# A change to a kernel

A Trainium2 kernel in raw Bass. Each change is traced through the code before it is run; then its result is given, and at the end why.

## The inputs

From the reference program:

~~~python
D_MODEL = 1024
BATCH = 1
SEQ = 256
DEPTH = 1
GRID_W = 64
CTX_LEN = 256
D_MIX = D_MODEL
D_FOURIER = D_MIX // 4
FOURIER_GROUPS = 4
D_FG = D_FOURIER // FOURIER_GROUPS
HEAD_DIM = 64
NA_HEADS = (D_MIX // 2) // HEAD_DIM
D_NA = NA_HEADS * HEAD_DIM
D_CONV = D_MIX - D_FOURIER - D_NA
CONV_WIDTH = 3
D_IN_PROJ = D_FOURIER + 3 * D_NA + 3 * D_CONV
NA_KH = 8
NA_KW = 16
NA_QB = 16
NA_KB = 32
N_GROUPS = 4
EXPERTS_PER_GROUP = 8
N_EXPERTS = N_GROUPS * EXPERTS_PER_GROUP
TOP_K = 2
D_EXPERT = 512
EPS = 1e-6
NEG_INF = -1e30
DEPTH_2 = 2
N_MIXERS = 4
D_FF = 2816
NORM_EPS = 1e-6
GN_EPS = 1e-5
ROPE_THETA = 10000.0
Q_BLOCK = 128
NEG_INF_2 = -1e30
A_HEADS = 16
A_HEAD_DIM = 64
A_PATTERNS = ((128, 1), (512, 4), (2048, 16))
A_GROUPS = len(A_PATTERNS)
A_WIDTH = A_GROUPS * A_HEADS * A_HEAD_DIM
B_HEADS = 16
B_NOPE = 64
B_ROPE = 32
B_QK = B_NOPE + B_ROPE
B_VDIM = 64
B_Q_RANK = 384
B_KV_RANK = 256
C_HEADS = 8
C_KDIM = 128
C_VDIM = 256
C_CHUNK = 128
D_WIDTH = 1024
LRU_C = 8.0
def setup_inputs(seed=0):
    out = dict(first_inputs(seed))
    for name, value in second_inputs(seed + 1).items():
        if name != "x":
            out[name + "_2"] = value
    return out
def setup_inputs(seed=0):
    import zlib
    import numpy as np
    out = dict(_drawn_inputs(seed))
    spreads = {}
    factors = {'rpb': 8.0,
     'b_rg': 8.0,
     'b_re': 5.021,
     'a_q_gain_2': 6.367,
     'a_k_gain_2': 6.363,
     'b_q_a_gain_2': 7.284,
     'b_kv_a_gain_2': 4.251,
     'b_q_gain_2': 8.0,
     'b_k_gain_2': 7.244}
    for name, (base, spread) in spreads.items():
        noise = np.random.default_rng([zlib.crc32(name.encode()), seed]).standard_normal(out[name].shape)
        drawn = base * np.exp(spread * noise) if base else spread * noise
        out[name] = __import__('jax').numpy.asarray(drawn.astype(out[name].dtype))
    for name, factor in factors.items():
        out[name] = (out[name] * factor).astype(out[name].dtype)
    return out
~~~

## The kernel

This version passes the check below. Parts that the changes do not touch are left out, as marked.

~~~python
import math
from contextlib import ExitStack
import numpy as np
import concourse.bass as bass
from concourse import mybir
ALU = mybir.AluOpType
ACT = mybir.ActivationFunctionType
AX = mybir.AxisListType
f32 = mybir.dt.float32
f32r = mybir.dt.float32r
i32 = mybir.dt.int32
D = 1024
KT = D // 128
T = 256
# ... lines 15 to 39 left out
EXPERTS, N_GROUPS = 32, 4
EPG = EXPERTS // N_GROUPS
CAP = 64
PAIR_STEPS = EXPERTS // 2
ROUNDS = T // CAP
# ... lines 45 to 54 left out
def keep_warm(e, M, bank, count):
    for _ in range(count):
        e.matmul(M.PS[:, bank, 0:128], M.ID[:], M.ID[:], start=True, stop=True)
# ... lines 58 to 71 left out
def norm_and_transpose(nc, M, n, kind, banks, late):
# ... lines 73 to 79 left out
    def turn(n4):
        t, q, _ = halves(n4)
        if n:
            e.wait_ge(M.x_ready, 4 * n + n4 + 1)
        elif n4 == 0:
            e.wait_ge(M.moe.fin, 1)
# ... lines 86 to 103 left out
    def square_of_sum(which, t):
        a.wait_ge(M.moe.fin, 1 if which == 0 else 2 + t)
# ... lines 106 to 136 left out
    def pool():
# ... lines 138 to 143 left out
        for t in range(NT):
# ... lines 145 to 152 left out
            if kind == "latent":
                for q, width in enumerate((B_QR, B_KVR)):
                    p.tensor_scalar(M.RSQ[:, 2 * t + q:2 * t + q + 1], r, width ** -0.5, None, ALU.mult).then_inc(M.rows_made, 1)
    def dve():
        if n == 0:
            late.first_low()
            for k in range(KT // 2):
                low(k)
            v.wait_ge(M.mix.cx_in, 32)
            for t in range(NT):
                v.tensor_tensor(M.XNF[:, t], X[:, t], M.NFR, ALU.mult).then_inc(M.moe.fin, 1)
            for k in range(KT // 2, KT):
                low(k)
            late.second_low()
            return
        for n4 in range(3):
            M.add[n - 1](n4)
        late.low()
        for k in range(KT // 2):
            low(k)
        M.add[n - 1](3)
        if between:
            late.second_low()
        for k in range(KT // 2, KT):
            low(k)
        if not between:
            late.second_low()
    def pe():
        for n4 in range(2 if n else 0, 3):
            turn(n4)
# ... lines 183 to 193 left out
def ffn(nc, M, n_norm, f, w_in, w_out, raw_free):
# ... lines 195 to 229 left out
    def act():
# ... lines 231 to 240 left out
        def chunk(j, i, further=True):
            silu(j, i)
            if further:
# ... lines 244 to 253 left out
        chunk(0, FF_TWICE - 1, further=False)
        M.after(n_norm).first_high()
        silu(1, FF_TWICE - 1)
    def dve():
        def dn_low(j, i):
            v.wait_ge(s.dn_hi[j], i + (u0 + 1))
            v.tensor_tensor(dn(M.LO, j), dn(M.RAW, j), dn(M.HI, j).bitcast(f32),
                            ALU.subtract).then_inc(s.dn_lo[j], 1)
        def hidden(j, i, first=False):
            v.wait_ge(s.gu_used[j], i + (u0 + 2))
            if first:
                v.wait_ge(M.row_out, f + 2)
            v.tensor_tensor(halved(M.GS[:, j]), FIRST if first else halved(GU[j]),
                            M.ROW.unsqueeze(1).broadcast_to([128, 2, T]), ALU.mult).then_inc(s.gs_done[j], 1)
            v.wait_ge(s.silu[j], i + (u0 + 1))
            v.wait_ge(s.dn_used[j], i + (u0 + 1))
            v.tensor_tensor(M.H[:, j], M.SG[:, j], M.GS[:, j, T:2 * T], ALU.mult).then_inc(s.h_done[j], 1)
            v.wait_ge(s.hh_done[j], i + (u0 + 1))
            v.tensor_tensor(M.HL[:, j], M.H[:, j], M.HH[:, j].bitcast(f32), ALU.subtract).then_inc(s.hl_done[j], 1)
        def chunk(j, i, first=False, further=True):
            hidden(j, i, first=first)
            if further:
                gu_low(j, i + 1)
            dn_low(1 - j, i + j)
        dn_low(0, 0)
        chunk(0, 0, first=True)
        if f == 0:
            v.wait_ge(M.mix.rs, 10)
            v.wait_ge(M.turned, 4)
            v.wait_ge(M.moe.fin, 3)
            for t in range(NT):
                v.tensor_scalar(X[:, t], M.XNF[:, t], M.RSB[:, t:t + 1], None, ALU.mult).then_inc(M.x_ready, 2)
        with v.Fori(1, FF_TWICE - 1) as i:
            chunk(1, i - 1)
            chunk(0, i)
        chunk(1, FF_TWICE - 2)
        chunk(0, FF_TWICE - 1, further=False)
        M.after(n_norm).first_low()
        hidden(1, FF_TWICE - 1)
    def add(n4):
        t, _, cols = halves(n4)
# ... lines 295 to 298 left out
    def pe():
# ... lines 300 to 304 left out
        def gate_up(j, i, first=False, between=None):
            e.wait_ge(s.gu_lo[j], i + (u0 + 2))
            e.wait_ge(s.gs_done[j], i + (u0 + 1))
            def both(k, low):
                for q in range(2):
                    for n, (w, x) in enumerate([(M.HI, XL)] if low else [(M.HI, XH), (M.LO, XH)]):
# ... lines 311 to 314 left out
            for q in range(0 if first else 2):
                for k in range(KT):
                    for n, (w, x) in enumerate([(M.HI, XH), (M.HI, XL), (M.LO, XH)]):
# ... lines 318 to 322 left out
        def down(j, i, first=False, last=False):
            e.wait_ge(s.dn_lo[j], i + (u0 + 2))
            e.wait_ge(s.hh_done[j] if last else s.hl_done[j], i + (u0 + 1))
            for n4 in range(4):
                t, _, cols = halves(n4)
                for n, (h, w) in enumerate([(M.HH, M.HI), (M.HH, M.LO), (M.HL, M.HI)]):
# ... lines 329 to 351 left out
def dilated(nc, M, n_norm, w_in, w_out, raw_free):
# ... lines 353 to 392 left out
    def project(i, j, q, t, ks=range(KT), first=False, between=None):
# ... lines 394 to 399 left out
        def each(k, low):
            for n, (x, w) in enumerate([(M.XL, M.HI)] if low else [(M.XH, M.HI), (M.XH, M.LO)]):
# ... lines 402 to 405 left out
        for k in () if first else ks:
            for n, (x, w) in enumerate([(M.XL, M.HI), (M.XH, M.LO), (M.XH, M.HI)]):
# ... lines 408 to 429 left out
    def inverse_rms(i, j, q):
        cols = slice(12 * q, 12 * q + 12)
        p.wait_ge(s.nr, i * 28 + (14 * j + 7 * q + 2))
        p.sem_inc(M.passed, 1)
# ... lines 434 to 490 left out
    def shifted(i, j, t):
        for h in range(2):
            v.wait_ge(t_.sc_full, softmax_of(i, j, t, h if t == 0 else 1) + 1)
            v.sem_inc(M.passed, 1)
# ... lines 495 to 511 left out
    def turn_weights(i, j, f):
# ... lines 513 to 515 left out
        for h in range(2):
# ... lines 517 to 519 left out
            for at, (col, _, _) in enumerate(blocks(f)):
# ... lines 521 to 528 left out
    def weighted(i, j, f):
# ... lines 530 to 533 left out
        for at, (_, kt, g) in enumerate(blocks(f)):
# ... lines 535 to 568 left out
        for (lo, hi), wait, sem in ((EARLY, raw_free[0], s.w_in[0]), (LATE, raw_free[1], M.late_in)):
# ... lines 570 to 572 left out
        for wait in raw_free:
# ... lines 574 to 645 left out
    def dve():
        def body(i, j, bi, bj, following, first=False):
            if not first:
                shifted(bi, bj, 0)
            low(i, j, 1)
            if not first:
                divided(bi, bj, 0)
                shifted(bi, bj, 1)
                divided(bi, bj, 1)
            square_sums(i, j, 0)
            if first:
                low(i, j, 2)
            rope_norm(i, j, 0)
            if not first:
                low(i, j, 2)
            square_sums(i, j, 1)
            rope_norm(i, j, 1)
            if following:
                low(*following, 0)
            else:
                low_out(0)
            if not first:
                output_low(bi, bj)
        body(0, 0, 0, 0, (0, 1), first=True)
        body(0, 1, 0, 0, (1, 0))
        with v.Fori(1, LAST) as i:
            body(i, 0, i - 1, 1, (i, 1))
            body(i, 1, i, 0, (i + 1, 0))
        body(LAST, 0, LAST - 1, 1, (LAST, 1))
        body(LAST, 1, LAST, 0, None)
        for t in range(NT):
            shifted(LAST, 1, t)
            divided(LAST, 1, t)
        for r in range(3):
            low_out(1, r, r + 1)
        M.after(n_norm).first_low()
    M.add.append(lambda n4: add_output(M, s, v, n4, PS[:, n4, :]))
    M.y_done.append((s.y_done, 4))
    def pe():
# ... lines 685 to 708 left out
        def out(n, ks):
            q, t = divmod(n, 2)
            for k in ks:
                tokens = slice(128 * t, 128 * t + 128)
                if k < SPLIT_ROWS:
                    at = slice(D * (k % 3) + 512 * q, D * (k % 3) + 512 * q + 512)
                    for c, (o, w) in enumerate([(OTH, M.HI), (OTH, M.LO), (OTL, M.HI)]):
# ... lines 716 to 770 left out
def add_output(M, s, v, n4, y):
    t, _, cols = halves(n4)
    v.wait_ge(s.y_done, n4 + 1)
    v.tensor_tensor(M.X[:, t, cols], y, M.X[:, t, cols], ALU.add).then_inc(M.x_ready, 1)
def latent(nc, M, n_norm, w_in, w_q_up, w_kv_up, w_out, raw_free):
# ... lines 776 to 891 left out
    def inverse_rms(m):
        p.wait_ge(s.nr, summed(m))
        p.sem_inc(M.passed, 1)
# ... lines 895 to 930 left out
    def shifted(m):
        for h in range(2):
            if m:
                v.wait_ge(t_.pt_full, FILLS + 2 * (m - 1) + h + 1)
            for t in range(NT):
                v.wait_ge(t_.sc_full, softmax_of(m, h, 1) + 1)
                v.sem_inc(M.passed, 1)
# ... lines 938 to 953 left out
    def turn_weights(m):
        for h in range(2):
# ... lines 956 to 960 left out
            for n, (t, col) in enumerate(((0, 0), (1, 0), (1, 128))):
# ... lines 962 to 969 left out
    def weighted(m):
        e.wait_ge(t_.o_free, OUTS + m)
        e.wait_ge(t_.pt_done, FILLS + 2 * m + 2)
        for n, (t, kt) in enumerate(((0, 0), (1, 0), (1, 1))):
# ... lines 974 to 996 left out
        for (lo, hi), wait, sem in ((EARLY, raw_free[0], s.w_in[0]), (LATE, raw_free[1], M.late_in)):
            wait(sp, 0)
            sp.dma_start(down_chunk(M.RAW, 0)[:, lo:hi], w_in_v[:, 0, lo:hi]).then_inc(sem, 16)
        for wait in raw_free:
# ... lines 1001 to 1010 left out
    def act():
        for t in range(NT):
            a.wait_ge(s.c_full, t + 1)
            a.wait_ge(M.rows_made, M.rows_before[n_norm] + 2 * t + 2)
            for q, n in enumerate((B_QR, B_KVR)):
# ... lines 1016 to 1054 left out
    def dve():
        n = Chain(v, s.nr)
        for t in range(NT):
            v.wait_ge(s.c_rs, t + 1)
            n.add(v.tensor_scalar(KPE[:, t], PS[:, 2 * t + 1, B_KVR:B_KVR + B_ROPE], M.RS[:, t:t + 1], None, ALU.mult))
            for q, (lo, hi) in enumerate(((0, B_QR), (B_QR, B_QR + B_KVR))):
                v.tensor_scalar(C[:, t, lo:hi], PS[:, 2 * t + q, 0:hi - lo], M.RSB[:, 2 * t + q:2 * t + q + 1],
                                M.RS[:, t:t + 1], ALU.mult, ALU.mult).then_inc(s.cn, 1)
        key_tables(n)
        rotate(0)
        square_sums(0)
        scale(0)
        rotate(1)
        square_sums(1)
        for n in range(PAIRS):
            if n + 1 < PAIRS:
                scale(n + 1)
            shifted(n)
            if n >= 2:
                output_low(n - 2)
            if n + 2 < PAIRS:
                rotate(n + 2)
            divided(n, 0)
            divided(n, 1)
            if n + 2 < PAIRS:
                square_sums(n + 2)
            if 1 <= n <= SPLIT_ROWS:
                row_low(n - 1)
        M.after(n_norm).first_low()
    M.add.append(lambda n4: add_output(M, s, v, n4, YB[n4]))
    M.y_done.append((s.y_done, 4))
    def pe():
        for c in range(2):
            e.wait_ge(s.w_lo[c], MIX_LOADS + 1)
            for t in range(NT):
                if (c, t) == (0, 0):
                    def each(k, low):
                        for q, (lo, hi) in enumerate(COLS):
                            for n, (x, w) in enumerate([(M.XL, M.HI)] if low else [(M.XH, M.HI), (M.XH, M.LO)]):
# ... lines 1094 to 1099 left out
                for q, (lo, hi) in enumerate(COLS):
                    for kk in range(KH):
                        k = KH * c + kk
                        for n, (x, w) in enumerate([(M.XL, M.HI), (M.XH, M.LO), (M.XH, M.HI)]):
# ... lines 1104 to 1108 left out
        keep_warm(e, M, 5, 8)
# ... lines 1110 to 1117 left out
        def out(n, ks):
            q, t = divmod(n, 2)
            for k in ks:
                e.wait_ge(t_.o_free, OUTS + k + 1)
                tokens, cols = slice(128 * t, 128 * t + 128), slice(512 * q, 512 * q + 512)
                if k < SPLIT_ROWS:
                    e.wait_ge(s.w_lo[0], MIX_LOADS + 2 + k)
                    for c, (o, w) in enumerate([(M.XH, M.HI), (M.XH, M.LO), (M.XL, M.HI)]):
# ... lines 1126 to 1132 left out
        keep_warm(e, M, 5, 9)
# ... lines 1134 to 1175 left out
def rope_tables(nc, M):
# ... lines 1177 to 1183 left out
    def dve():
        n = Chain(v, s.ch)
        v.wait_ge(M.small_in, M.n_small)
        n.add(v.tensor_copy(M.POSF[:], M.POS[:]))
        n.wait()
        for t in range(NT):
            n.add(v.tensor_scalar(ANG[:, t], M.FREQ[:], M.POSF[:, t:t + 1], None, ALU.mult))
        n.wait()
        for which, quarter in enumerate((0.0, 0.25)):
            tr, cs = TURNS[:, which], CS[:, which]
            n.add(v.tensor_scalar(tr, ANG[:], 1 / two_pi, quarter, ALU.mult, ALU.add))
            n.wait()
            n.add(v.tensor_scalar(tr, tr, magic, None, ALU.add))
            n.wait()
            n.add(v.tensor_scalar(tr, tr, magic, None, ALU.subtract))
            n.wait()
            n.add(v.scalar_tensor_tensor(cs, tr, -c1, ANG[:], ALU.mult, ALU.add))
            n.wait()
            n.add(v.scalar_tensor_tensor(cs, tr, -c2, cs, ALU.mult, ALU.add))
            n.wait()
            n.add(v.tensor_scalar(cs, cs, quarter * two_pi, 3.1415925, ALU.add, ALU.min))
            n.wait()
            n.add(v.tensor_scalar(cs, cs, -3.1415925, None, ALU.max))
            n.wait()
        v.sem_inc(s.reduced, 1)
        v.wait_ge(s.sines, 1)
        n = Chain(v, s.ch, n.n)
        for t in range(NT):
            for q in range(2):
                for sin_lo, sin_hi, fl, g0, w, tab_c, tab_s in (
                        (0, 1, 0, 0, 32, M.ROPE_A[:, t, 0, q], M.ROPE_A[:, t, 1, q]),
                        (0, 1, 32, 64, 16, M.ROPE_B[:, t, q, B_NOPE:B_QK], M.ROPE_B[:, t, q, B_QK:])):
                    gains = M.HG[:, 160 * q:160 * q + 160]
                    g1 = gains[:, 0:32] if w == 32 else gains[:, 128:144]
                    g2 = gains[:, 32:64] if w == 32 else gains[:, 144:160]
                    cos, sin = CS[:, 1, t, fl:fl + w], CS[:, 0, t, fl:fl + w]
                    n.add(v.tensor_tensor(tab_c[:, 0:w], g1, cos, ALU.mult))
                    n.add(v.tensor_tensor(tab_c[:, w:2 * w], g2, cos, ALU.mult))
                    n.add(v.scalar_tensor_tensor(tab_s[:, 0:w], g2, -1.0, sin, ALU.mult, ALU.mult))
                    n.add(v.tensor_tensor(tab_s[:, w:2 * w], g1, sin, ALU.mult))
            n.add(v.tensor_tensor(M.ROPE_B[:, t, 0, 0:B_NOPE], M.HG[:, 64:128], M.HG[:, 224:288], ALU.mult))
        n.wait()
# ... lines 1226 to 1304 left out
def first_mixer(nc, M, A, rope_act, rope_dve):
# ... lines 1306 to 1317 left out
    def uses():
        order = [(0, 0), (1, 0), (0, 1), (1, 1)]
        order += [(c, side) for c in range(2, len(CHUNKS)) for side in range(2 if CHUNKS[c][1] == "v" else 1)]
        for n, (c, side) in enumerate(order):
            yield n, c, CHUNKS[c][1], CHUNKS[c][2], side
    USES = list(uses())
    assert len(USES) == N_USES
    LAST_USE = {c: n for n, c, *_ in USES}
# ... lines 1326 to 1336 left out
    def sync():
        sp.dma_start(M.CRAW[:], A["conditions"]).then_inc(s.c_in, 16)
        for to, what in ((M.POS, A["positions"]), (M.FREQ, A["freq"]), (M.HG, A["head_gains"]), (M.ID, A["identity"]), (M.GC, A["gains"])):
# ... lines 1340 to 1347 left out
        sp.dma_start(M.MASK[:, 0:1504], A["constants"]).then_inc(M.small2, 16)
        sp.dma_start(M.WF, A["w_fourier"].rearrange("(k p) n -> p k n", p=128)).then_inc(M.small2, 16)
        sp.dma_start(M.WR, A["w_router"].rearrange("(k p) n -> p k n", p=128)).then_inc(M.small2, 16)
        sp.dma_start(M.BR[0:1], A["b_router"]).then_inc(M.small2, 16)
# ... lines 1352 to 1369 left out
    def pool():
# ... lines 1371 to 1382 left out
        for g0 in range(KT):
            p.dma_start(M.N2[16 * g0:16 * g0 + 16], A["gains"][:, GC_N2 + g0:GC_N2 + g0 + 1]
                        .rearrange("(p k) a -> p (k a)", k=KT), allow_slow_non_contiguous=True).then_inc(M.moe.rows_in, 16)
        for g, first, dst in ((1, 2, M.SH2), (2, 0, M.MSC[:, 2])):
            p.wait_ge(M.ada.mr, 4 * g + 4)
            for half in range(2):
                row = 32 * (first + half)
                p.dma_start(dst[64 * half:64 * half + 64], M.MR[row:row + 1, g, :]).then_inc(M.moe.rows_in, 16)
        p.wait_ge(M.moe.rows_in, 16 * 12)
        p.wait_ge(s.ch, 6)
        p.dma_start(M.GC[:, GC_N1:GC_N1 + KT], A["norm_final"][0:1].rearrange("a (k p) -> p (a k)", p=128),
                    allow_slow_non_contiguous=True).then_inc(M.moe.rows_in, 16)
        p.wait_ge(M.moe.rows_in, 16 * 13)
        p.tensor_tensor(M.GC[:, 0:KT], M.GC[:, 0:KT], M.GC[:, GC_N1:GC_N1 + KT], ALU.mult).then_inc(M.rows_made, 1)
    def act():
# ... lines 1398 to 1423 left out
        def use_out(n):
            _, c, kind, at_, side = USES[n]
# ... lines 1426 to 1483 left out
    def dve():
# ... lines 1485 to 1532 left out
        def sum_rows(count):
            for _ in range(count):
# ... lines 1535 to 1570 left out
        r = Chain(v, M.moe.rt)
        v.wait_ge(M.moe.rows_in, 16 * 12)
# ... lines 1573 to 1575 left out
        v.wait_ge(M.small2, 64)
# ... lines 1577 to 1580 left out
        v.wait_ge(M.moe.lg_full, 1)
        r.add(v.tensor_tensor(M.BROW[0:1], PS[0:1, 7, 0:N_GROUPS + EXPERTS], M.BR[0:1], ALU.add))
        v.wait_ge(M.moe.lg_full, 2)
        r.add(v.tensor_copy(M.BALL, PS[:, 7, 64:64 + N_GROUPS + EXPERTS]))
        for n4 in range(4):
# ... lines 1586 to 1598 left out
    def pe():
# ... lines 1600 to 1618 left out
        keep_warm(e, M, 5, 18)
        def use_half(n, m):
            _, c, kind, at_, side = USES[n]
# ... lines 1622 to 1626 left out
            for k in range(KT):
                if m == 0 and n in (0, 2):
                    e.wait_ge(s.xl, KT * side + k + 1)
                for q, (w, x) in enumerate([(hi, xh), (hi, xl), (lo, xh)]):
# ... lines 1631 to 1667 left out
        def fourier_channels():
            e.wait_ge(M.small2, 64)
# ... lines 1670 to 1675 left out
        def fourier_positions():
            e.wait_ge(s.fo_done, 2)
            for kc in range(2):
                for n, (t, q) in enumerate([(0, 0), (0, 1), (1, 0), (1, 1)]):
# ... lines 1680 to 1693 left out
        def router_row():
            e.wait_ge(M.small2, 64)
# ... lines 1696 to 1698 left out
            mm.then_inc(M.moe.lg_full, 1)
        def router_bias():
            e.wait_ge(M.moe.rt, 5)
            e.matmul(PS[:, 7, 64:64 + NL], M.ONES[0:1, :], M.BROW[0:1], start=True, stop=True).then_inc(M.moe.lg_full, 1)
# ... lines 1703 to 1707 left out
        def router(t):
# ... lines 1709 to 1713 left out
            mm.then_inc(M.moe.lg_full, 1)
# ... lines 1715 to 1749 left out
        for n4 in range(4):
            t, q = divmod(n4, 2)
            for at, k in enumerate((2, 3, 4, 5, 0, 1, 6, 7)):
# ... lines 1753 to 1770 left out
            if n4 == 2:
                e.wait_ge(s.xu, 4)
                e.wait_ge(M.moe.rt, 6)
# ... lines 1774 to 1781 left out
        keep_warm(e, M, 4, 19)
    return sync, act, pool, dve, pe
def experts(nc, M, A):
    e, a, v, sp, p, s = nc.tensor, nc.scalar, nc.vector, nc.sync, nc.gpsimd, M.moe
# ... lines 1786 to 1796 left out
    RING_IN = [(M.rope.reduced, 1)] + [(sem, 0) for sem in M.steps.w_in] + [(M.ada.mt, 3)] + \
# ... lines 1798 to 1817 left out
    def passes(first, end):
        s = M.steps
# ... lines 1820 to 1825 left out
        def load(g, m, n):
            to, loaded, _ = place(n, m)
# ... lines 1828 to 1831 left out
        def step_loads(i, q, r, done=0):
            for m in range(done, LOADS):
                n = LOADS * (PAIR_STEPS * r + q) + m
# ... lines 1835 to 1839 left out
        def sync():
            if first == 0:
                for m in range(LOADS):
# ... lines 1843 to 1851 left out
                    if m == 8:
                        sp.wait_ge(M.mix.gb_done, 4)
                        sp.wait_ge(M.moe.rows_in, 16 * 12)
# ... lines 1855 to 1865 left out
            for r in range(first // PAIR_STEPS, end // PAIR_STEPS):
                with sp.Fori(0 if r else 1, PAIR_STEPS // 4) as i:
# ... lines 1868 to 1895 left out
        def act():
            def body(it, par, further=True):
                silu(it)
                if further:
                    gathered(it + 1, 0)
                turned(it, par)
                if further:
# ... lines 1903 to 1912 left out
            body(end - 1, 1, further=False)
# ... lines 1914 to 1922 left out
        def accumulate(it, bank=lambda c: c % 2):
            for c in range(4):
                v.wait_ge(s.sc_full, it * 4 + (c + 1))
                xs = M.X[:, c // 2, 512 * (c % 2):512 * (c % 2) + 512]
                v.tensor_tensor(xs, PS[:, bank(c), :], xs, ALU.add).then_inc(s.acc, 1)
# ... lines 1928 to 1945 left out
        def accumulate_last(it):
            for n in range(4):
# ... lines 1948 to 1950 left out
                v.tensor_tensor(xs, PS[:, t, :], xs, ALU.add).then_inc(s.acc, 1)
        def dve():
            def body(it, par, starting=False, further=True):
                hidden(it)
                if not starting:
                    accumulate(it - 1)
                if further:
                    v.wait_ge(s.cm_full, it + 1)
                    hot(it + 2, par)
                y_out(it, par)
            hot(first, 0)
            hot(first + 1, 1)
            if first == 0:
                counts()
            v.wait_ge(M.mix.gb_done, 4)
            body(first, 0, starting=True)
            with v.Fori(first // 2, end // 2 - 2) as i:
                body(i * 2 + 1, 1)
                body(i * 2 + 2, 0)
            body(end - 3, 1)
            body(end - 2, 0, further=False)
            left = None if first else any_left(v)
            hidden(end - 1)
            accumulate(end - 2, bank=lambda c: 2 + c)
            y_out_last(end - 1, 1)
            accumulate_last(end - 1)
            v.wait_ge(s.acc, 4 * end)
            return left
# ... lines 1979 to 1996 left out
        def gate_up(i, q4):
            it = i * 4 + q4
            at_least(e, s.h_done, it)
            if not isinstance(it, int) or it > 1:
                e.wait_ge(s.acc, it * 4 - 4)
# ... lines 2002 to 2011 left out
        def scatter_ahead(it, par):
            e.wait_ge(s.yl_done, it + (1 + extra))
            for c in range(4):
                for n, y in enumerate((YSH, YSL)):
# ... lines 2016 to 2018 left out
        def scatter_last(it, par):
            for n in range(4):
# ... lines 2021 to 2023 left out
                if n >= 2:
                    e.wait_ge(s.acc, it * 4 + (n - 1))
                for part, y in enumerate((YSH, YSL)):
# ... lines 2027 to 2029 left out
        def scatter(it, par):
            e.wait_ge(s.yl_done, it + (1 + extra))
            for c in range(4):
                if c >= 2:
                    e.wait_ge(s.acc, it * 4 + (c - 1))
                for n, y in enumerate((YSH, YSL)):
# ... lines 2036 to 2081 left out
        def pe():
            gather(first, 0)
            gate_up(first // 4, 0)
            gather(first + 1, 1)
            turn(first, 0)
            if first:
                e.wait_ge(s.yl_done, first + extra)
            down_product(first // 4, 0)
            def steps_from(i, ns):
                for n in ns:
                    it = i * 4 + n
                    gate_up(i, n)
                    gather(it + 1, 1 - n % 2)
                    turn(it, n % 2)
                    scatter(it - 1, 1 - n % 2)
                    down_product(i, n)
            if first == 0:
                steps_from(0, range(1, 5))
            with e.Fori(first // 4 or 1, end // 4 - 1) as i:
                steps_from(i, range(1, 5))
            left = None if first else any_left(e)
            steps_from(end // 4 - 1, range(1, 3))
            if first:
                last_step()
            return left
        def last_step():
            it = end - 1
            gate_up(end // 4 - 1, 3)
            scatter_ahead(it - 1, 0)
            turn(it, 1)
            e.wait_ge(s.acc, it * 4 - 2)
            down_product(end // 4 - 1, 3, last=True)
            scatter_last(it, 1)
        return sync, act, dve, pe, last_step
    sync1, act1, dve1, pe1, last_step = passes(0, PAIR_STEPS)
    sync2, act2, dve2, pe2, _ = passes(PAIR_STEPS, ROUNDS * PAIR_STEPS)
    def other_rounds(eng, left, steps):
        with eng.If(left > 0):
            eng.wait_ge(M.steps.acc, 4 * PAIR_STEPS)
            steps()
    def sync():
        sync1()
        def steps():
            sync2()
            sp.wait_ge(M.steps.used, LOADS * ROUNDS * PAIR_STEPS)
        other_rounds(sp, any_left(sp), steps)
        sp.wait_ge(M.steps.used, LOADS * (PAIR_STEPS - 1) + 6)
        sp.dma_start(M.NFR, A["norm_final"]).then_inc(M.mix.cx_in, 16)
    def act():
        for t in range(NT):
            a.wait_ge(M.mix.xu, 4 * t + 4)
            a.wait_ge(M.mix.sq, 4 + t)
            a.activation(M.m_JUNK, M.X[:, t], ACT.Square, accum_out=M.SS[:, t:t + 1]).then_inc(M.mix.sq, 1)
            if t == 0:
                for b in range(2):
                    a.wait_ge(M.mix.turned, KT + b + 1)
                    a.activation(M.XT2[:, 4 * b:4 * b + 4, 0:128], PS[:, 6 + b, :].rearrange("p (k n) -> p k n", k=4),
                                 ACT.Copy).then_inc(M.mix.xh, 1)
        a.wait_ge(M.mix.rs, 6)
        a.activation(XN[:, 1].rearrange("p (k q) -> p k q", k=KT), M.X[:, 1].rearrange("p (q k) -> p k q", k=KT),
                     ACT.Copy, scale=M.RS[:, 1:2]).then_inc(M.mix.xh, 1)
        a.wait_ge(s.ge, 1)
        a.activation(M.GE, M.GE, ACT.Exp).then_inc(s.ex, 1)
        a.wait_ge(s.ed, 1)
        a.activation(M.ED, M.ED, ACT.Exp).then_inc(s.ex, 1)
        act1()
        other_rounds(a, any_left(a), act2)
        M.after(-1).first_high()
    def pool():
        for t in range(NT):
            r = M.RS[:, t:t + 1]
            p.wait_ge(M.mix.sq, 4 + t + 1)
            p.tensor_scalar(r, M.SS[:, t:t + 1], 1 / D, EPS, ALU.mult, ALU.add).then_inc(M.mix.rs, 1)
            p.wait_ge(M.mix.rs, 2 * t + 3)
            p.tensor_tensor(r, r, M.HF[:, 0:1], ALU.pow).then_inc(M.mix.rs, 1)
        p.wait_ge(M.mix.sq, 4 + 2 * NT)
        p.tensor_scalar(M.RSB[:, 0:NT], M.SS[:], 1.0, EPS, ALU.mult, ALU.add).then_inc(M.mix.rs, 1)
        p.tensor_scalar(M.RSB[:, NT:2 * NT], M.SS[:], EPS, EPS, ALU.add, ALU.mult).then_inc(M.mix.rs, 1)
        p.wait_ge(M.mix.rs, 8)
        p.wait_ge(M.mix.sq, 4 + 3 * NT)
# ... lines 2162 to 2168 stand in the diff
            v.tensor_copy(M.XT2[:, 4 * b:4 * b + 4, 128:256], PS[:, b, :].rearrange("p (k n) -> p k n", k=4)).then_inc(M.mix.tm, 1)
        n.wait()
        v.wait_ge(M.mix.rs, 6)
        for t in range(NT):
            v.wait_ge(s.lg_full, t + 3)
            n.add(v.scalar_tensor_tensor(lg[:, t], PS[:, 2 + t, 0:NL], M.RS[:, t:t + 1], M.BALL, ALU.mult, ALU.add))
        n.wait()
        gl, el = lg[:, :, 0:N_GROUPS], lg[:, :, N_GROUPS:]
        MX = M.MX
        by_tile = lambda ap: ap.rearrange("p (t n) -> p t n", t=NT)
        GE, OHG, T4 = by_tile(M.GE), by_tile(M.OHG), by_tile(M.T4)
        EM, T32, OH1, OH2, ED = by_tile(M.EM), by_tile(M.T32), by_tile(M.OH1), by_tile(M.OH2), M.ED
        over = lambda col, w: col.unsqueeze(2).broadcast_to([128, NT, w])
        row = lambda r, w: r.unsqueeze(1).broadcast_to([128, NT, w])
        def step(ins):
            n.add(ins)
            n.wait()
        def first_largest(x, mx, hot, tmp, w):
            step(v.tensor_reduce(mx, x, axis=AX.X, op=ALU.max))
            step(v.tensor_tensor(tmp, x, over(mx, w), ALU.is_equal))
            step(v.tensor_tensor(tmp, tmp, row(M.DESC[:, EXPERTS - w:EXPERTS], w), ALU.mult))
            step(v.tensor_reduce(M.PK, tmp, axis=AX.X, op=ALU.max))
            step(v.tensor_tensor(hot, tmp, over(M.PK, w), ALU.is_equal))
        first_largest(gl, MX[:, 0:2], OHG, T4, N_GROUPS)
        v.tensor_tensor(GE, gl, over(MX[:, 0:2], N_GROUPS), ALU.subtract).then_inc(s.ge, 1)
        step(v.tensor_scalar(T4, OHG, -FAR, FAR, ALU.mult, ALU.add))
        by_group = lambda ap: ap.rearrange("p t (g e) -> p t g e", e=EPG)
        step(v.tensor_tensor(by_group(EM), by_group(el), T4.unsqueeze(3).broadcast_to([128, NT, N_GROUPS, EPG]), ALU.add))
        first_largest(EM, MX[:, 2:4], OH1, T32, EXPERTS)
        step(v.scalar_tensor_tensor(EM, OH1, 2 * FAR, EM, ALU.mult, ALU.add))
        first_largest(EM, MX[:, 4:6], OH2, T32, EXPERTS)
        v.tensor_tensor(ED, MX[:, 4:6], MX[:, 2:4], ALU.subtract).then_inc(s.ed, 1)
        v.tensor_tensor(EM, OH1, OH2, ALU.add).then_inc(s.sel, 1)
        v.wait_ge(s.ex, 1)
        step(v.tensor_reduce(M.GW, GE, axis=AX.X, op=ALU.add))
        step(v.reciprocal(M.GW, M.GW))
        v.wait_ge(s.ex, 2)
        step(v.tensor_scalar(M.P1, ED, 1.0, None, ALU.add))
        step(v.reciprocal(M.P1, M.P1))
        step(v.tensor_tensor(M.P1, M.P1, M.GW, ALU.mult))
        step(v.tensor_tensor(M.P2, M.P1, ED, ALU.mult))
        n.add(v.tensor_tensor(OH1, OH1, over(M.P1, EXPERTS), ALU.mult))
        n.add(v.tensor_tensor(OH2, OH2, over(M.P2, EXPERTS), ALU.mult))
        n.wait()
        n.add(v.tensor_tensor(CW[:, :, 0:EXPERTS], OH1, OH2, ALU.add))
        v.wait_ge(s.rk_full, 1)
        v.wait_ge(s.sel, 1)
        step(v.scalar_tensor_tensor(KEY[:, :, 0:EXPERTS], by_tile(PS[:, 1, 0:64]), 1.0, EM, ALU.add, ALU.mult))
        M.counts_from = 6 + n.n
        left = dve1()
        def rounds():
            m = Chain(v, s.keys)
            for r in range(1, ROUNDS):
                at = slice(EXPERTS * r, EXPERTS * r + EXPERTS)
                m.add(v.tensor_scalar(KEY[:, :, at], KEY[:, :, 0:EXPERTS], -float(CAP * r), None, ALU.add))
# ... lines 2224 to 2232 stand in the diff
            out = PS[:, 1, 32 * t:32 * t + 32]
            e.matmul(out, M.UPPER[:], EM[:, t], start=True, stop=t == 0)
            if t:
                e.matmul(out, M.ONES[:], EM[:, 0], start=False, stop=True)
        for t in range(NT):
            m = e.matmul(PS[0:1, 6, 64:96], M.ONES[:, 0:1], EM[:, t], start=t == 0, stop=t == 1)
        m.then_inc(s.rk_full, 1)
        e.wait_ge(M.mix.gb_done, 4)
# ... lines 2241 to 2253 stand in the diff
        M = Names()
        def sb(name, shape, dtype=f32):
            return c.enter_context(nc.sbuf_tensor(name, shape, dtype))
        def sem(name):
            return c.enter_context(nc.semaphore(name))
        def sems(prefix, names):
            return [sem(prefix + n) for n in names.split()]
        def for_each(n_buffers, prefix, names):
            return [[sem(f"{prefix}{n}{b}") for b in range(n_buffers)] for n in names.split()]
        M.X = sb("X", [128, NT, D])
        M.ID = sb("ID", [128, 128])
        M.GC = sb("GC", [128, N_GC])
        with nc.sbuf_tensor("XH_SLOT", [128, SR], f32) as M.XH_SLOT:
            pass
        M.XH = sb("XH", [128, KT, T], f32r)
        with nc.sbuf_tensor("SPARE", [128, 3072], f32) as M.SPARE:
            pass
        M.XL, M.HH, M.HL = sb("XL", [128, KT, T], f32r), sb("HH", [128, 2, T], f32r), sb("HL", [128, 2, T], f32r)
        M.RAW = sb("RAW", [128, 2, SLOT])
        with nc.sbuf_tensor("SPLIT", [128, 4 * SLOT], f32) as M.SPLIT:
            pass
        M.HI, M.LO = sb("HI", [128, 2, SLOT], f32r), sb("LO", [128, 2, SLOT], f32r)
        with nc.sbuf_tensor("R_MASK", [128, 11776 + N_MASK], f32) as M.R_MASK:
            pass
        with nc.sbuf_tensor("R_SPLIT", [128, 11776], f32r) as M.RR:
            pass
        M.R = sb("R", [128, 11776])
        M.MASK = sb("MASK", [128, N_MASK])
        M.ROPE_A, M.ROPE_B = sb("ROPE_A", [128, NT, 2, 2, AD]), sb("ROPE_B", [128, NT, 2, B_QK + B_ROPE])
        M.SS, M.RS, M.HF = sb("SS", [128, NT]), sb("RS", [128, NT]), sb("HF", [128, 24])
        M.HG, M.FREQ = sb("HG", [128, 320]), sb("FREQ", [128, 48])
        M.POS, M.POSF = sb("POS", [128, NT], i32), sb("POSF", [128, NT])
        M.SSH, M.RSH, M.SSB, M.RSB = sb("SSH", [128, 24]), sb("RSH", [128, 24]), sb("SSB", [128, 4]), sb("RSB", [128, 4])
        M.SS4, M.RS4 = M.SSB, M.RSB
        stats = sb("STATS", [128, 12])
        M.NM, M.SM, M.RC = ([stats[:, 4 * n + b:4 * n + b + 1] for b in range(4)] for n in range(3))
        M.FLAG = sb("FLAG", [1, 1], i32)
# ... lines 2291 to 2306 left out
        M.WF = carve(2, FH, at=11268)
        M.MC, M.CRAW = carve(96), carve(KT, 2)
        M.CS = M.SPARE[:, 2048:2048 + 32 * KT].rearrange("p (k n) -> p k n", k=KT)
        M.MSC, M.SH2, M.ONES = carve(3, KT), carve(KT), carve(128)
        M.N2 = carve(KT)
        M.WR, M.BR = carve(KT, N_GROUPS + EXPERTS), carve(N_GROUPS + EXPERTS)
        M.DFT = M.MASK[:, 0:1280]
        M.UPPER, M.IOTA, M.DESC = M.MASK[:, 1280:1408], M.MASK[:, 1408:1472], M.MASK[:, 1472:1504]
        M.MR = M.R[:, R_SLOTS * SR:R_SLOTS * SR + 1536].rearrange("p (g n) -> p g n", g=3)
        tm = carve(4, T, at=0)
        M.TM = [tm[:, k] for k in range(4)]
        M.JUNK1 = carve(D)
        M.r_ANG, M.r_TURNS, M.r_CS = carve(NT, 48), carve(2, NT, 48), carve(2, NT, 48)
        M.QT0, M.KT0, M.V0 = carve(4, T, at=0), carve(4, 2 * T), carve(4, 512)
        M.FT, M.BT, M.CT0, M.HT0 = carve(2, T), carve(2, T), carve(2, T), carve(2, T)
        M.XN, M.CX = carve(NT, D), carve(NT, D)
        M.mix_XN = M.XN
        M.mix_OT = carve(KT, T, at=7168)
        M.ACC = carve(SR, at=7168)
        M.FA, M.m_PT, M.CHP = carve(2, 512, at=9216), carve(512), carve(2, T + 2)
        M.FOT = carve(512, at=5120)
        M.G2B, M.G1B = carve(D, at=0), carve(D, at=6144)
        M.TMPX = [carve(512, at=2048), carve(512)]
        beside = [M.RAW[:, n // 2, SR + 512 * (n % 2):SR + 512 * (n % 2) + 512] for n in range(4)]
        M.BIAS = beside
        M.BIASZ = M.RAW[:, :, SR:].rearrange("p a (b n) -> p a b n", b=2)[:, :, :, T:]
        M.moe_XN = carve(NT, D, at=1024)
        M.XT2 = carve(KT, T)
        M.XNF = carve(NT, D, at=3072)
        M.XG, M.SGM, M.HM, M.HT, M.YS = carve(KT, 128), carve(512), carve(512), carve(512), carve(D)
        M.OH, M.SW = carve(2, NT, 128), carve(2)
        M.KEY, M.CW = carve(NT, KEYS), carve(NT, KEYS)
        M.SLOT14, M.SLOT18 = carve(SR), arena[:, 6656:6656 + SR]
        M.NFR, M.m_JUNK = M.R[:, 3 * SR:3 * SR + D], M.SLOT14[:, 0:D]
        M.CNT = carve(1)[0:1]
        M.LG = carve(NT * (N_GROUPS + EXPERTS), at=5120)
        M.GE, M.OHG, M.T4 = carve(8), carve(8), carve(8)
        M.EM, M.T32, M.OH1, M.OH2 = carve(64), carve(64), carve(64), carve(64)
        M.MX, M.PK, M.ED, M.GW, M.P1, M.P2 = carve(6), carve(2), carve(2), carve(2), carve(2), carve(2)
        M.WRS, M.BALL, M.BROW = carve(KT, N_GROUPS + EXPERTS, at=5632), carve(N_GROUPS + EXPERTS), carve(N_GROUPS + EXPERTS)
        M.SC2 = carve(KT)
# ... lines 2348 to 2351 left out
        M.a_SC = [[carve(384, at=base), carve(768)], [beyond(0, 384), beyond(384, 768)]]
        M.a_PT = [[carve(384), carve(384)], [beyond(1152, 384), beyond(1536, 384)]]
        M.b_SC, M.b_PT = carve(768, at=base), carve(768)
        base = base + 384 + 768 + 384 + 384
        end[0] = base
        M.a_QK, M.a_SQ, M.a_QR = carve(2, NT, AW), carve(NT, AW), carve(2, NT, AW)
        M.a_QT, M.a_KT, M.a_V = carve(2, GROUPS, T), carve(2, GROUPS, T), carve(2, NT, AW)
        M.b_C, M.b_CT = carve(NT, B_IN, at=base), carve(5, T)
        M.b_PRE, M.b_SQ, M.b_QR = carve(NT, 4, B_QK), carve(NT, 4, B_QK), carve(NT, 4, B_QK)
        M.b_QKT, M.b_WO = carve(4, T)[0:B_QK], carve(D)
        M.b_V = arena[:, end[0]:end[0] + 4 * NT * 2 * B_V].rearrange("p (m t h d) -> p m t h d", m=4, t=NT, h=2)
        carve(4 * NT * 2 * B_V)
        after_b_V = end[0]
        M.GS, M.ROW_SCALE, M.ROW = carve(2, 2 * T, at=5120), carve(NT, 128), carve(T)
        M.SG, M.H = carve(2, T), carve(2, T)
        end[0] = after_b_V
        M.b_SWAP, M.b_KPE, M.b_KA, M.b_KB = carve(NT, 2, B_ROPE), carve(NT, B_ROPE), carve(NT, B_ROPE), carve(NT, B_ROPE)
        M.PS = c.enter_context(nc.psum_tensor("PS", [128, 8, 512], f32))
        M.TRB = M.PTB = [M.PS[:, 6, :], M.PS[:, 7, :]]
        M.OB = M.PS[:, 5, 0:T]
        (M.x_ready, M.squared, M.turned, M.xh_done, M.xl_done, M.rstd, M.rows_made, M.small_in) = \
            sems("", "x_ready squared turned xh_done xl_done rstd rows_made small_in")
        M.small2, M.ones_set, M.out_written = sems("", "small2 ones_set out_written")
        M.late_in = sem("late_in")
        M.att = Names()
        (M.att.sc_full, M.att.sc_read, M.att.exp_done, M.att.recip, M.att.p_ready, M.att.pt_full, M.att.pt_done, M.att.pv_done) = \
            sems("t_", "sc_full sc_read exp_done recip p_ready pt_full pt_done pv_done")
        M.att.o_free, = sems("t_", "o_free")
        M.ffn = Names()
        M.ffn.y_done, = sems("f_", "y_done")
        (M.ffn.gu_in, M.ffn.dn_in, M.ffn.gu_hi, M.ffn.gu_lo, M.ffn.dn_hi, M.ffn.dn_lo, M.ffn.gu_used, M.ffn.dn_used) = \
            for_each(2, "f_", "gu_in dn_in gu_hi gu_lo dn_hi dn_lo gu_used dn_used")
        M.ffn.silu, M.ffn.gs_done, M.ffn.h_done, M.ffn.hh_done, M.ffn.hl_done = for_each(2, "f_", "silu gs_done h_done hh_done hl_done")
        M.dil = Names()
        (M.dil.y_done, M.dil.wo_in, M.dil.fb_full, M.dil.fb_free, M.dil.nr, M.dil.rs, M.dil.qt_full, M.dil.qt_done) = \
            sems("a_", "y_done wo_in fb_full fb_free nr rs qt_full qt_done")
        M.dil.w_in, M.dil.w_hi, M.dil.w_lo = for_each(2, "a_", "w_in w_hi w_lo")
        M.lat = Names()
        (M.lat.y_done, M.lat.wo_in, M.lat.fb_full, M.lat.squares, M.lat.nr, M.lat.rs, M.lat.c_full, M.lat.c_out) = \
# ... lines 2391 to 2409 left out
        M.moe = Names()
        (M.moe.ge, M.moe.ed, M.moe.ex, M.moe.sel, M.moe.counted, M.moe.rt, M.moe.lg_full, M.moe.rk_full) = \
            sems("e_", "ge ed ex sel counted rt lg_full rk_full")
        M.moe.fin, M.moe.keys, M.moe.rows_in = sems("e_", "fin keys rows_in")
        M.steps = Names()
        (M.steps.oh, M.steps.xg_full, M.steps.xg_done, M.steps.silu, M.steps.h_done, M.steps.ht_full, M.steps.ht_done, M.steps.cm_full) = \
            sems("s_", "oh xg_full xg_done silu h_done ht_full ht_done cm_full")
        (M.steps.cm_done, M.steps.yh_done, M.steps.yl_done, M.steps.y_done, M.steps.sc_full, M.steps.acc) = \
            sems("s_", "cm_done yh_done yl_done y_done sc_full acc")
        M.steps.used, = sems("s_", "used")
        M.steps.w_in, = for_each(3, "s_", "w_in")
        M.passed = sem("passed")
        M.n_small = 16 * 5
        def router_read(sp):
            sp.wait_ge(M.moe.lg_full, 4)
            sp.wait_ge(M.mix.sq, 4 + NT)
        M.router_read = router_read
        def after_experts(sp, j):
            sp.wait_ge(M.steps.used, LOADS * (PAIR_STEPS - 1) + 2 * j)
# ... lines 2429 to 2437 left out
        mixer = first_mixer(nc, M, A, *rope_tables(nc, M))
        M.XN = M.moe_XN
        moe = experts(nc, M, A)
        M.OT, M.JUNK = ot, junk
        M.add, M.turn, M.y_done = [], [], []
        phases, all_parts = [], []
        M.RSQ = M.SSH[:, 12:16]
        kinds = ("ffn", "dilated", "ffn", "ffn", "latent", "ffn")
        M.ffn_before = [n + 1 for n, kind in enumerate(kinds[:-1]) if kind == "ffn"]
# ... lines 2447 to 2450 left out
        for n, kind in enumerate(kinds):
# ... lines 2452 to 2467 left out
            phases.append((sync, n_act, act, n_pool, pool, n_dve, dve, n_pe, pe))
        block = c.enter_context(nc.Block())
        @block.sync
        def _(sp):
            mixer[0]()
            moe[0]()
            for n, (sync, *_) in enumerate(phases):
                sync()
                if n == 0:
                    sp.wait_ge(M.x_ready, 4)
                    sp.dma_start(M.MASK[:], A["mask"]).then_inc(M.small2, 16)
            for n4 in range(4):
                t, _, cols = halves(n4)
                sp.wait_ge(M.x_ready, 24 + n4 + 1)
                sp.dma_start(out[128 * t:128 * t + 128, cols], M.X[:, t, cols]).then_inc(M.out_written, 16)
            sp.wait_ge(M.out_written, 64)
        @block.scalar
        def _(a):
            a.dma_start(M.X[:], A["x"].rearrange("(t p) n -> p t n", p=128)).then_inc(M.mix.x_in, 16)
            mixer[1]()
            moe[1]()
            for _, norm, act, *_ in phases:
                norm()
                act()
        @block.gpsimd
        def _(p):
            p.memset(M.HF[:], -0.5).then_inc(M.ones_set, 1)
            p.memset(M.ONES, 1.0).then_inc(M.ones_set, 1)
            p.memset(M.MR, 0.0).then_inc(M.ones_set, 1)
            p.memset(M.CS, 0.0).then_inc(M.ones_set, 1)
            p.wait_ge(M.ones_set, 4)
            mixer[2]()
            moe[2]()
            for _, _, _, norm, pool, *_ in phases:
                norm()
                pool()
        @block.vector
        def _(v):
            for j in range(2):
                v.sem_inc(M.ffn.h_done[j], 1)
# ... lines 2508 to 2532 stand in the diff
    given = {name: np.asarray(value) for name, value in inputs.items()}
    def columns(vector):
        return vector.reshape(-1, 128).T
    def on_all(row):
        return np.broadcast_to(row, (128, row.shape[-1]))
    def two(name):
        return given[name].reshape(given[name].shape[1:])
    zero_or_far = lambda ok: np.where(ok, 0.0, FAR).astype(np.float32)
    q, k = np.arange(T)[:, None], np.arange(T)[None, :]
    gap = q - k
    bands = [zero_or_far((gap >= 0) & (gap % dilation == 0) & (gap <= window)) for window, dilation in ((128, 1), (512, 4), (2048, 16))]
    causal = zero_or_far(gap >= 0)
    mask = np.concatenate([b[:128, :128] for b in bands] + [b[128:] for b in bands] + [causal[:128, :128], causal[128:]], axis=1)
    freq = np.concatenate([10000.0 ** (-np.arange(32) * 2.0 / 64), 10000.0 ** (-np.arange(16) * 2.0 / 32)])
    n64, n256 = np.arange(64), np.arange(T)
    angle64 = 2 * np.pi * ((n64[:, None] * n64[None, :]) % 64) / 64
    angle256 = 2 * np.pi * ((n256[:, None] * n256[None, :]) % T) / T
    both = lambda m: np.kron(np.eye(2), m)
    tiles = lambda m: m.reshape(NT, 128, T).transpose(1, 0, 2).reshape(128, NT * T)
    norm = 1 / math.sqrt(64 * T)
    constants = np.concatenate([both(np.cos(angle64)), both(np.sin(angle64)), tiles(np.cos(angle256) * norm),
                                tiles(-np.sin(angle256) * norm), np.triu(np.ones((128, 128)), 1),
                                on_all(np.arange(64.0)[None]), on_all(np.arange(32.0, 0.0, -1.0)[None])], axis=1)
    row, col = n256 // 64, n256 % 64
    start = np.clip(col - 8, 0, 64 - 16)[:, None]
    inside = (col[None, :] >= start) & (col[None, :] < start + 16)
    bias = two("rpb")[:, row[None, :] - row[:, None] + 7, np.clip(col[None, :] - col[:, None] + 15, 0, 30)]
    bias = np.where(inside[None], bias, np.float32(FAR))
    A = dict(
        x=given["x"][0], ctx=given["ctx"][0],
        conditions=np.stack([given["c"][0], given["c_ctx"]], axis=-1).reshape(KT, 128, 2).transpose(1, 0, 2),
        w_ada=two("w_ada"), b_ada=given["b_ada"], w_in=two("w_in"), w_fourier=two("w_fourier"), w_out=two("w_out"),
        w_router=np.concatenate([two("w_rg"), two("w_re")], axis=1),
        b_router=np.concatenate([given["b_rg"], given["b_re"]], axis=1),
        w_gate=two("w_gate"), w_up=two("w_up"), w_down=two("w_down"), norm_final=on_all(given["norm_final"][None]),
# ... lines 2568 to 2583 left out
~~~

## The check

Each version is built for the chip and then run in the instruction-level simulator with its race detector on. The run must end, and the outputs must be finite and agree with the reference within bounds. A version can fail by a data race, a semaphore race, a deadlock, NaN or inf, wrong values, a read of memory that it has not written, or a refusal by the build. The simulator fills memory that was never written with NaN and refuses most reads of bytes that still belong to an earlier tile.

## Change 1, to the kernel above

~~~diff
--- before.py
+++ after.py
@@ -2162,7 +2162,7 @@
         p.tensor_tensor(M.RSB[:, NT:2 * NT], M.RSB[:, NT:2 * NT], M.SSB[:, 0:NT], ALU.add).then_inc(M.mix.rs, 1)
         p.wait_ge(M.mix.rs, 9)
         p.tensor_tensor(M.RSB[:], M.RSB[:], M.HF[:, 0:2 * NT], ALU.pow).then_inc(M.mix.rs, 1)
-    def dve():
+    def dve(further):
         n = Chain(v, s.rt, 6)
         for b in range(2):
             v.wait_ge(M.mix.turned, KT + 2 + b + 1)
@@ -2224,9 +2224,15 @@
                 m.add(v.tensor_copy(CW[:, :, at], CW[:, :, 0:EXPERTS]))
             m.wait()
             dve2()
-        other_rounds(v, left, rounds)
-        v.sem_inc(s.fin, 1)
-    def pe():
+        with v.If(left < 1):
+            v.sem_inc(s.fin, 1)
+            further()
+        with v.Else():
+            v.wait_ge(M.steps.acc, 4 * PAIR_STEPS)
+            rounds()
+            v.sem_inc(s.fin, 1)
+            further()
+    def pe(further):
         e.wait_ge(s.sel, 1)
         EM = M.EM.rearrange("p (t n) -> p t n", t=NT)
         for t in range(NT):
@@ -2241,13 +2247,14 @@
         keep_warm(e, M, 4, 3)
         e.wait_ge(M.mix.xh, 2 * KT + 3)
         left = pe1()
-        with e.If(left > 0):
-            last_step()
+        last_step()
+        with e.If(left < 1):
+            keep_warm(e, M, 2, 4)
+            further()
+        with e.Else():
             e.wait_ge(M.steps.acc, 4 * PAIR_STEPS)
             pe2()
-        with e.Else():
-            last_step()
-            keep_warm(e, M, 2, 4)
+            further()
     return sync, act, pool, dve, pe
 def program(nc, A, out):
     with ExitStack() as c:
@@ -2508,25 +2515,28 @@
                 v.sem_inc(M.ffn.gs_done[j], 1)
                 v.sem_inc(M.ffn.gu_lo[j], 1)
                 v.sem_inc(M.ffn.dn_lo[j], 1)
+            def further():
+                for n, (_, _, _, _, _, norm, dve, _, _) in enumerate(phases):
+                    norm()
+                    if n == 1:
+                        v.wait_ge(M.small2, 80)
+                    dve()
+                for n4 in range(4):
+                    M.add[-1](n4)
             mixer[3]()
-            moe[3]()
-            for n, (_, _, _, _, _, norm, dve, _, _) in enumerate(phases):
-                norm()
-                if n == 1:
-                    v.wait_ge(M.small2, 80)
-                dve()
-            for n4 in range(4):
-                M.add[-1](n4)
+            moe[3](further)
         @block.tensor
         def _(e):
             for j in range(2):
                 e.sem_inc(M.ffn.gu_used[j], 1)
                 e.sem_inc(M.ffn.dn_used[j], 1)
             mixer[4]()
-            moe[4]()
-            for *_, norm, pe in phases:
-                norm()
-                pe()
+            def further():
+                for *_, norm, pe in phases:
+                    norm()
+                    pe()
+            mixer[4]()
+            moe[4](further)
 def kernel(**inputs):
     import concourse.bacc as bacc
     from concourse.bass_utils import run_bass_kernel_spmd
~~~

### Trace

1. The diff, hunk by hunk.
 - (a) `def dve():` in `experts` becomes `def dve(further):`. No memory or semaphore.
 - (b) On the vector engine, `other_rounds(v, left, rounds)` plus `v.sem_inc(s.fin, 1)` becomes `v.If(left < 1)` / `v.Else()`. Each arm increments `M.moe.fin` and calls `further()`; the else arm first waits on `M.steps.acc` and calls `rounds()`. `def pe()` becomes `def pe(further)`.
 - (c) On the tensor engine, `last_step()` leaves the two arms and stands before the `If`. The condition turns to `left < 1`, and each arm ends in `further()`. `keep_warm(e, M, 2, 4)` touches bank 2.
 - (d) In the vector block, the six phases and the last `M.add[-1](n4)` become `further`, passed to `moe[3]`.
 - (e) In the tensor block, the context line `mixer[4]()` stays, a `further` is defined, and a line `mixer[4]()` is added before `moe[4](further)`.

2. Hunk (b): does either arm lose a wait? The old path was `with eng.If(left > 0): eng.wait_ge(M.steps.acc, 4 * PAIR_STEPS); steps()`, then `fin` once. With `left` = 0 the new path does `fin` then the phases. With `left` >= 1 it waits `acc` >= 64, runs `rounds()`, then `fin`, then the phases. One arm runs, so `fin` rises by one here, as before. The readers' first threshold, `M.moe.fin` >= 1, still follows the expert accumulation: `dve1` ends in `v.wait_ge(s.acc, 4 * end)`. This closes.

3. Does building the phases twice disturb builder-side state? `M.add.append(...)` and `M.y_done.append(...)` stand beside the `def`s in `dilated` and `latent`, not inside `dve`. In `latent.dve`, `Chain(v, s.nr)` is made anew on each call. `further` runs `norm()` and `dve()` on the same closures, and only one copy executes. Some bodies are left out, such as `M.after`, so nothing more can be said of them. Nothing printed breaks here.

4. Hunk (c): is the order of the tail kept? Before, the `left > 0` arm did `last_step()`, the wait on `acc` >= 64, `pe2()`; the else arm did `last_step()`, `keep_warm`. Now `last_step()` comes first in both cases. `any_left(e)` was already read inside `pe1` before `steps_from(end // 4 - 1, range(1, 3))`, so `left` does not move. Both arms then reach the phases. The wait list is the same, arm by arm.

5. Hunk (d): the order on the vector engine is `mixer[3]()`, `moe[3](further)`, phases, last adds. The wait `v.wait_ge(M.small2, 80)` for `n == 1` is kept. Call by call this equals the old sequence.

6. Hunk (e): does the added `mixer[4]()` replace the earlier one? The diff's context line `             mixer[4]()` carries no minus sign. The header says 25 old lines and 28 new; counting 13 context lines with 12 removed and 15 added gives 25 and 28. Both calls therefore stand in the new file: the tensor block calls `mixer[4]()`, then again `mixer[4]()`, then `moe[4](further)`. `first_mixer` returns `sync, act, pool, dve, pe`, so index 4 is its tensor program, and it is issued twice. The other four engines call theirs once.

7. What holds the second pass back? Its waits are those of the first, such as `e.wait_ge(M.moe.rt, 5)`, `e.wait_ge(M.moe.rt, 6)`, `e.wait_ge(M.small2, 64)`, `e.wait_ge(s.fo_done, 2)`, `e.wait_ge(s.xu, 4)`. They are `wait_ge` against constant counts that the first pass has already seen reached, and no printed line clears a semaphore. So no wait re-orders the second pass against consumers of the first pass's last results. It does not stall; it runs through. A hang there is not what the printed lines show.

8. Which consumers are still at work then? `experts.act` reads banks 6 and 7: `a.wait_ge(M.mix.turned, KT + b + 1)`, then `a.activation(M.XT2[:, 4 * b:4 * b + 4, 0:128], PS[:, 6 + b, :]...)`, with `M.mix.xh` incremented. `experts.dve` reads banks 0 and 1 into `M.XT2[..., 128:256]`, then `PS[:, 2 + t, 0:NL]` after `lg_full` >= 3 and 4. These values come from the tensor engine's mixer program. The tensor engine's waits that cover these reads are in `moe[4]`: `e.wait_ge(s.sel, 1)` at its start and `e.wait_ge(M.mix.xh, 2 * KT + 3)` later. Both now stand after the second pass.

9. Does the second pass write one of those banks? `router_bias` does `e.matmul(PS[:, 7, 64:64 + NL], M.ONES[0:1, :], M.BROW[0:1], ...)`, with NL = 36: bank 7, columns 64 to 99, all quadrants. The scalar engine's read with b = 1 covers bank 7, columns 0 to 511. In the first pass this write came before the transposes; in the second it comes after them, with its wait on `rt` >= 5 long met. The Trainium skill's PSUM page says two engines on one bank and quadrant at once is a collision that the hardware does not arbitrate, and that the guard must be a semaphore. No printed wait orders this pair. Lines of the mixer's `pe` are left out, but any wait there has a threshold set for the first pass, before `moe[1]()` made that read.

10. Could other effects come earlier? Repeated increments of `M.moe.lg_full`, beyond 4, come from the same engine after the first ones, so thresholds 1 to 4 are still met by the first increments. An attention semaphore shared with later phases through `FILLS`, such as `pt_full`, would be ahead of its count, which releases readers early; that is later. Stale operands would also give wrong logits in banks 2 and 3, but those reads are themselves unordered.

11. Forecast: the restructured `If`/`Else` and the moved `last_step()` hold. The duplicated `mixer[4]()` is certain on every schedule to issue matmuls into banks that the scalar and vector engines read with no ordering. A data race on PSUM should be met first; doubled semaphore counts, wrong values or a hang rank behind it.

Verdict before the run: it fails with a data race (chance of passing: 3 in 100).

### Result

The version failed with a data race.

~~~text
RaceCondition: Single-core race (core 0)
READ(R) without proper synchronization with prior op WRITE(R) that updates d_r_in0 to 128, but this READ only waited on d_r_in0 >= 112. The prior op is SDMA packets on HWDGE queue of SP (qSPDynamicHW) engines 0,1,2,3,4,5,6,7,8,9,10,11,12,13,14,15 (#74 on engine 0).
Prior Instruction I-171 :  SP DMACopy out=[dt.float32@R_set:[[11776, 128], [1, 2048]]] in=[dt.float32@w_down_set+526336:[[4096, 128], [1, 2048]]] queue=qSPDynamicHW mode=Copy oob_is_err=True cce_op=AluOpType.bypass single_packet=False ant_dge_precooked=True  update:S[d_r_in0]+=16
Current Instruction I-8708 :  PE Matmult wait:S[d_r_in0]>=16 out=[dt.float32@PS_set:[[4096, 32], [1, 512]]] in=[dt.float32@R_set:[[11776, 1], [1, 512]], dt.float32@ARENA_set+11924:[[12544, 1], [1, 32]]] start_tensor_calc=True stop_tensor_calc=False tile_size=(32, 32) tile_position=(0, 0) 
~~~

## Trying a fix

Step 6 found the fault: the tensor block calls `mixer[4]()` twice. I-8708, a PE Matmult waiting only for `d_r_in0` >= 16, is likely the second pass reading `R_set` where I-171, SP's later `w_down` load, brings `d_r_in0` to 128. Dropping the added call suffices.

~~~diff
--- before.py
+++ after.py
@@ -2536,5 +2536,4 @@
                     norm()
                     pe()
-            mixer[4]()
             moe[4](further)
 def kernel(**inputs):
~~~

The tensor engine again issues the mixer once, so every `d_r_in0` threshold meets the load it was written for. The earlier `mixer[4]()` stays. What remains is the phases built in both arms: left-out bodies such as `M.after` or the doubled `M.add` and `M.y_done` entries could hold builder state, and the moved `last_step()` may trip something the first fault hid. Steps 2 to 5 find the printed part sound. Chance of passing: 77 in 100.

The patched version passed the check.

The pass confirms that the duplicate call was the fault; the patched version was not run on a chip. The patch cures it and gives up nothing the change wanted. No run tested the moved `last_step()` alone. Two readings need correction: the message says "only waited on d_r_in0 >= 112", 16 being the matmul's own wait, and `M.add` and `M.y_done` are not doubled, since their appends stand outside `dve`. That I-8708 belongs to the second pass rests on left-out lines, as "likely" admits.

## Why change 1 failed

Unless it is ordered before the DMA, a read must be ordered after the writing DMA's completion, as by a wait, its own or one that it follows, for the count to which that DMA raises the semaphore. The message reports that this count was missed, and the Trainium skill's page "DMA: Bandwidth & Descriptors" agrees that only the full count means the data has landed. Before the change the tensor engine ran the mixer once, with its expert reads after it in `moe[4]`. On a chip the replayed matmul could take expert weights, or a mix of old and new bytes, in place of the mixer's data.

The trace in hindsight. Step 6 decided it: the second `mixer[4]()` was found, and its counts hold (13 + 12 = 25, 13 + 15 = 28). Step 7 gave the right mechanism, constant waits already met.

Step 11 is false where it says "A data race on PSUM should be met first". The reported pair is an SP DMA write and a matmul read of `R_set`, in SBUF.

The bank 7 pair of step 9 is not shown by the message and was not tested alone; the repair removes it along with the replay. Step 9's claim that any left-out wait has a threshold set "before `moe[1]()` made that read" is unsupported: the mixer's `router(t)` raises `M.moe.lg_full`, likely to the counts 3 and 4 that `experts.dve` awaits, and its left-out lines may wait for the copies into `M.XT2`, which include that bank 7 read. Step 8's placing of the covering waits in `moe[4]`, step 10's "themselves unordered" and step 11's "certain on every schedule" are unsupported for the same reason. Step 7's "it runs through" and step 10's `FILLS` remark rested on left-out lines. The first result does not settle the doubled semaphore counts. The patched version has no second pass.

To carry over. When a diff moves calls into a helper for one engine, check that each program is issued once per engine: a replay meets constant semaphore waits that are already satisfied, so those waits do not hold it back from buffers since reloaded.
